# A change to a kernel

A Trainium2 kernel in raw Bass. Each change is traced through the code before it is run; then its result is given, and at the end why.

## The inputs

From the reference program:

~~~python
D_MODEL = 2048
BATCH = 1
SEQ = 512
DEPTH = 1
DEC_BATCH = 8
DEC_SEQ = 4
PAST_LEN = 4096
PAGE_SIZE = 128
D_MIX = D_MODEL
D_GLA = D_MIX // 2
GLA_HEADS = 4
GLA_DK = D_GLA // 2 // GLA_HEADS
GLA_DV = D_GLA // GLA_HEADS
GLA_RANK = 16
GLA_TAU = 16.0
GLA_CHUNK = 64
D_CONV = D_MIX // 4
CONV_W = 3
D_CM = D_MIX // 4
CM_HEADS = 4
CM_HD = D_CM // CM_HEADS
CM_CHUNK = 128
D_FF = ((8 * D_MODEL + 3 * 256 - 1) // (3 * 256)) * 256
EPS = 1e-6
IN_SIZES = (GLA_HEADS * GLA_DK, GLA_HEADS * GLA_DK, D_GLA, D_GLA, GLA_RANK,
            D_CONV, D_CONV, D_CONV, D_CM, D_CM)
D_IN = sum(IN_SIZES)
kernel_name = "hybrid_gla_shortconv_chunkmlp_step"
_drawn_inputs = setup_inputs
def setup_inputs(seed: int = 0) -> dict:
    key = jax.random.key(seed)
    ks = jax.random.split(key, 24)
    nrm = lambda k, s: jax.random.normal(k, s, dtype=jnp.float32)
    return {
        "x_prompt": nrm(ks[0], (BATCH, SEQ, D_MODEL)),
        "x_sample": nrm(ks[1], (DEC_BATCH, DEC_SEQ, D_MODEL)),
        "state_gla": nrm(ks[2], (DEPTH, DEC_BATCH, GLA_HEADS, GLA_DK, GLA_DV)),
        "state_conv": nrm(ks[3], (DEPTH, DEC_BATCH, CONV_W - 1, D_CONV)),
        "norm1_g": 1.0 + 0.05 * nrm(ks[4], (DEPTH, D_MODEL)),
        "w_in": nrm(ks[5], (DEPTH, D_MODEL, D_IN)) * D_MODEL ** -0.5,
        "w_a2": nrm(ks[6], (DEPTH, GLA_RANK, GLA_HEADS * GLA_DK)) * GLA_RANK ** -0.5,
        "b_a": 0.1 * nrm(ks[7], (DEPTH, GLA_HEADS * GLA_DK)),
        "gla_g": 1.0 + 0.05 * nrm(ks[8], (DEPTH, D_GLA)),
        "conv_w": nrm(ks[9], (DEPTH, CONV_W, D_CONV)) * CONV_W ** -0.5,
        "conv_b": 0.01 * nrm(ks[10], (DEPTH, D_CONV)),
        "cm_ln_g": 1.0 + 0.05 * nrm(ks[11], (DEPTH, D_CM)),
        "cm_ln_b": 0.01 * nrm(ks[12], (DEPTH, D_CM)),
        "cm_ws": 0.1 * nrm(ks[13], (DEPTH, CM_HEADS, CM_CHUNK, CM_CHUNK)),
        "cm_bs": 1.0 + 0.1 * nrm(ks[14], (DEPTH, CM_HEADS, CM_CHUNK)),
        "w_out": nrm(ks[15], (DEPTH, D_MIX, D_MODEL)) * D_MIX ** -0.5,
        "norm2_g": 1.0 + 0.05 * nrm(ks[16], (DEPTH, D_MODEL)),
        "w_gate": nrm(ks[17], (DEPTH, D_MODEL, D_FF)) * D_MODEL ** -0.5,
        "w_up": nrm(ks[18], (DEPTH, D_MODEL, D_FF)) * D_MODEL ** -0.5,
        "w_down": nrm(ks[19], (DEPTH, D_FF, D_MODEL)) * D_FF ** -0.5,
        "final_g": 1.0 + 0.05 * nrm(ks[20], (D_MODEL,)),
    }
def setup_inputs(seed=0):
    import zlib
    import numpy as np
    out = dict(_drawn_inputs(seed))
    spreads = {}
    factors = {'gla_g': 3.239, 'conv_b': 8.0, 'cm_ln_b': 5.759, 'cm_bs': 3.194, 'norm2_g': 2.826}
    for name, (base, spread) in spreads.items():
        noise = np.random.default_rng([zlib.crc32(name.encode()), seed]).standard_normal(out[name].shape)
        drawn = base * np.exp(spread * noise) if base else spread * noise
        out[name] = __import__('jax').numpy.asarray(drawn.astype(out[name].dtype))
    for name, factor in factors.items():
        out[name] = (out[name] * factor).astype(out[name].dtype)
    return out
~~~

## The kernel

This version passes the check below. Parts that the changes do not touch are left out, as marked.

~~~python
from contextlib import ExitStack
import concourse.bass as bass
from concourse import mybir
F32 = mybir.dt.float32
F32R = mybir.dt.float32r
I32 = mybir.dt.int32
ALU = mybir.AluOpType
ACT = mybir.ActivationFunctionType
P = 128
D = 2048
KT = D // P
TP = 512
DB, DS = 8, 4
TS = DB * DS
T = TP + TS
QB = P + DS
TH = T // 2
HEADS, DK, DV, RANK = 4, 128, 256, 16
CHUNK = 64
# ... lines 20 to 24 left out
T_Q, T_K, T_CV, T_CU, T_V, T_CONV, T_R, N_IN = 1, 5, 9, 13, 17, 25, 37, 45
HK = KT // 2
CH = HK * P
# ... lines 28 to 39 stand in the diff
C11, C22, C12, C21 = range(4)
PARTS = ((0, 0), (1, 1), (0, 1), (1, 0))
T_OF = (0, 3, 1, 2)
T_LAST = HK - 1
MIX_ORDER = list(range(HK, KT)) + list(range(HK))
# ... lines 45 to 55 left out
BLOCKS = tuple((a * TH + at, skip, w) for a in range(2)
# ... lines 57 to 61 left out
A_KINDS = ("var1", "z", "b", "mu", "var_cm", "vvt", "p", "s", "on")
V_KINDS = A_KINDS + ("kdt", "zc", "vt", "qs")
def mixer_plan():
# ... lines 65 to 70 left out
    order = [piece for c in sorted(plan) for piece in plan[c]]
    return plan, order
class Count:
    def __init__(self):
        self.n = 0
# ... lines 76 to 82 stand in the diff
            return ctx.enter_context(nc.sbuf_tensor(name, shape, dt))
        def sem(name):
            return ctx.enter_context(nc.semaphore(name))
# ... lines 86 to 93 left out
        w_hi = sb("w_hi", [P, RING, CH], F32R)
        w_lo = sb("w_lo", [P, RING, CH], F32R)
# ... lines 96 to 102 left out
        with ExitStack() as late:
            sg_hi = late.enter_context(nc.sbuf_tensor("sg_hi", [P, 3, HK, TH], F32R))
            sg_lo = late.enter_context(nc.sbuf_tensor("sg_lo", [P, 3, HK, TH], F32R))
            hst = late.enter_context(nc.sbuf_tensor("hst", [P, 4, T], F32))
            w_22 = late.enter_context(nc.sbuf_tensor("w_22", [P, CH], F32))
            w_12 = late.enter_context(nc.sbuf_tensor("w_12", [P, CH], F32))
            w_s = late.enter_context(nc.sbuf_tensor("w_s", [P, CH], F32))
        with ExitStack() as states:
# ... lines 111 to 116 stand in the diff
        vs4 = sb("vs4", [P, HEADS * DV], F32R)
        kd4 = sb("kd4", [P, HEADS * DK], F32R)
        S = sb("S", [P, HEADS, DV])
        with nc.sbuf_tensor("alw", [P, KT, P], F32R) as alw:
# ... lines 121 to 139 left out
        mxf = mix[:].rearrange("p k t -> p (k t)")
# ... lines 141 to 155 left out
        acc = [ctx.enter_context(nc.psum_tensor(f"acc{i}", [P, 2, 512], F32)) for i in range(2)]
        g01 = ctx.enter_context(nc.psum_tensor("g01", [P, 2, 512], F32))
        g23 = ctx.enter_context(nc.psum_tensor("g23", [P, 2, 512], F32))
        g = [g01[:, 0, :], g01[:, 1, :], g23[:, 0, :], g23[:, 1, :]]
        w_11, w_21 = w_raw[:, 0, :], w_raw[:, 1, :]
        pa, pb, pc, pd = acc[1], acc[0], g01, g23
        opf_hi, opf_lo = (o[:].rearrange("p k t -> p (k t)").rearrange("p (f k t) -> p f k t", f=4, k=HK)
                          for o in (op_hi, op_lo))
        xg = trf.rearrange("p (i b t) -> p i b t", i=HK, b=4)
        hid = tmp[:].rearrange("p a t -> p (a t)").rearrange("p (b t) -> p b t", b=4)
# ... lines 166 to 169 left out
        w_t = hsf[:, 4 * TH:4 * TH + CH]
# ... lines 171 to 176 stand in the diff
            return acc[t % 2][:, :, 0:TH]
# ... lines 178 to 183 left out
        w_landed = [sem(f"w_landed{i}") for i in range(RAW)]
        hi_ready = sem("hi_ready")
        lo_ready = sem("lo_ready")
# ... lines 187 to 189 left out
        op_h = sem("op_h")
        op_rdy = sem("op_rdy")
        sq_done = sem("sq_done")
        sq_add = sem("sq_add")
        chunk_done = sem("chunk_done")
        acc_free = sem("acc_free")
        inter = sem("inter")
        post_v = sem("post_v")
# ... lines 198 to 210 left out
        mix_done = sem("mix_done")
        s0_split_h = sem("s0_split_h")
        s0_split = sem("s0_split")
# ... lines 214 to 219 stand in the diff
        std_done = sem("std_done")
        rstd_ok = sem("rstd_ok")
        h_out = sem("h_out")
        h_in = [sem(f"h_in{i}") for i in range(BATCHES)]
# ... lines 224 to 228 left out
        t_rdy = sem("t_rdy")
# ... lines 230 to 256 left out
        stored = sem("stored")
        plan, order = mixer_plan()
        def number(piece):
            return order.index(piece) + 1
# ... lines 261 to 271 stand in the diff
            return PAIRS_H[(s - FT) // BATCHES]
        def block_of(s, idx):
            return (w_11, w_s[:], w_s[:], w_12[:], w_11 if s <= FT else w_t, w_s[:], w_22[:])[idx]
# ... lines 275 to 278 left out
        def _(sp):
            def load(slot, src, c, cols=CH):
                if not isinstance(c, int) or c >= 4:
                    sp.wait_ge(hi_ready, c - 3)
                    sp.wait_ge(lo_ready, c - 3)
                sp.dma_start(w_raw[:, slot % RAW, 0:cols], src).then_inc(w_landed[slot % RAW], 16)
# ... lines 285 to 292 left out
            for i in range(2, 8):
                load_x(i)
                if i in (3, 5):
                    load(4 + i // 4, w_in[2 + i // 4], 4 + i // 4)
            for dst, src in ((idn[:], ident), (triu[:], tri), (mA[:], maskA), (mS[2 * TS:], maskS), (bm[:], bmask),
# ... lines 298 to 303 stand in the diff
                sp.wait_ge(post_v, parts(V_KINDS, ("s", i + 2)))
                sp.dma_start(s0_dram(gla_s, i), S0[:, i % 2, :]).then_inc(s0_out[i % 2], 16)
            def load_s0(i, again=0):
                if again and i >= 2:
                    sp.wait_ge(s0_out[i % 2], 16 * (i // 2))
# ... lines 309 to 314 left out
            for c in range(6, C_OUT):
# ... lines 316 to 325 left out
                if c == S_AT[-1] + 8:
                    sp.wait_ge(post_v, parts(V_KINDS, ("p", PAIRS - 1)))
                    sp.dma_start(gla_p.rearrange("h d e -> d h e"), S[:]).then_inc(stored, 16)
                    sp.wait_ge(inter, number(("s", 9)))
# ... lines 330 to 335 stand in the diff
                elif pairs_of(s) == 4:
                    src = w_d4[4 * (s - FT - 2 * BATCHES) + j]
                else:
                    src = w_d3[4 * (s - FT) + j]
                if s == 0:
                    if j < 2:
                        sp.wait_ge(hi_ready, C_ST - 3 + j)
                        sp.wait_ge(lo_ready, C_ST - 3 + j)
# ... lines 344 to 347 left out
                else:
# ... lines 349 to 355 stand in the diff
                for d, t in zip(hf_dram, (hf_hi, hf_lo)):
                    sp.dma_start(d.rearrange("f p j t -> p f j t")[:, :, j, :], t[:].bitcast(F32)).then_inc(hf_out, 16)
            def load_form(c, p):
                j, h, e = PAIR_AT[c], PAIRS_H[c], 4 * (c % 2)
                for d, t in zip(hf_dram, (form_hi, form_lo)):
                    sp.dma_start(t[p][:, e:e + h, :].bitcast(F32), d[HID_FORM[p], :, j:j + h, :])\
# ... lines 362 to 378 stand in the diff
            sp.dma_start(conv_o, cst[:]).then_inc(stored, 16)
            for s in range(1, FT):
# ... lines 381 to 387 stand in the diff
                if s % 2 == 0 and s >= 4:
# ... lines 389 to 391 left out
            sp.wait_ge(hf_out, 32 * PAIRS_H[0])
# ... lines 393 to 458 left out
        def _(act):
            own, took = Count(), Count()
            def chain(ins):
                ins.then_inc(a_own, 1)
                act.wait_ge(a_own, own.up())
# ... lines 464 to 467 left out
            def split_hi(c, slot):
                act.wait_ge(w_landed[slot % RAW], landed(c, slot))
                if not isinstance(c, int) or c >= 6:
                    act.wait_ge(chunk_done, c - 3)
                nc.scalar.copy(w_hi[:, slot % RING, :], w_raw[:, slot % RAW, :]).then_inc(hi_ready, 1)
# ... lines 473 to 560 left out
            def evac(t):
                if T_CV <= t < T_V:
                    j = t - T_CV
                    take()
                    m = mix[:, 12 + j if t < T_CU else 4 + j, :]
                    nc.scalar.activation(m, m, ACT.Gelu).then_inc(gelu_done, 1)
# ... lines 567 to 581 stand in the diff
                if c % 2 and c > 5:
                    evac(c // 2)
# ... lines 584 to 586 left out
                if c == OSQ_AT:
                    act.wait_ge(post_v, parts(V_KINDS, ("s", 9)))
                    act.wait_ge(post_v, parts(V_KINDS, ("p", PAIRS - 1)))
                    out_squares(0)
# ... lines 591 to 599 stand in the diff
                nc.scalar.activation(tmp[:, n % 2, :], src, ACT.Square).then_inc(hsq_done, 1)
# ... lines 601 to 608 stand in the diff
                nc.scalar.copy(sg_hi[:, 1:3, i, :], xg[:, i, 2:4, :]).then_inc(sg_h, 1)
            def last_single_hi(i):
                act.wait_ge(xg_done, KT - 1 + i)
                b = slice(0, 1) if i == 0 else slice(1, 3)
# ... lines 613 to 619 stand in the diff
                return slice(s % 2, s % 2 + 1) if s < FT else slice(0, 2)
            def bank_read(s, piece):
                act.wait_ge(c_read, 4 * s + piece + (1 if s < FT else 5))
            def to_sbuf(out, bank, s, ready):
                nc.scalar.copy(out[:, sides(s)], bank[:, sides(s), 0:TH]).then_inc(ready, 1)
            def seed_d(s):
                bank_read(s, C21)
                nc.scalar.copy(pd[:, sides(s), 0:TH], pb[:, sides(s), 0:TH]).then_inc(seeded_d, 1)
# ... lines 628 to 667 left out
            def finish_part(i):
# ... lines 669 to 674 left out
                act.wait_ge(part_sq, i + 1)
# ... lines 676 to 701 stand in the diff
            form_t_hi(2, 0, HK, 3 * HK + 1)
# ... lines 703 to 746 left out
        def _(pe):
# ... lines 748 to 755 left out
            def chunk(c, slot, t, par, ks, start, stop, rhs_hi=op_hi, rhs_lo=op_lo, ready=None):
                pe.wait_ge(hi_ready, c - 1)
                pe.wait_ge(lo_ready, c - 1)
                if start and not isinstance(t, int) or start and t > 2:
                    pe.wait_ge(acc_free, t - 1)
                for j, k in enumerate(ks):
                    if ready is not None:
                        ready(k)
                    last = products(par, slot, j, k, start and j == 0, stop and j == len(ks) - 1, rhs_hi, rhs_lo)
                last.then_inc(chunk_done, 1)
# ... lines 766 to 801 left out
            def piece(kind, i):
# ... lines 803 to 903 left out
                last.then_inc(inter, 1)
            for c in range(3, C_OUT):
                if c > 3:
                    t, half = c // 2, c % 2
# ... lines 908 to 925 stand in the diff
                pe.wait_ge(lo_ready, c - 1)
                fresh = idx < 2
                for q in sides:
                    out = banks[idx][:, q, 0:TH]
                    at = (q * h if len(sides) > 1 else 0)
                    for j in range(h):
                        if ready is not None:
                            ready(j)
                        w_h = w_hi[:, slot, (at + j) * P:(at + j + 1) * P]
# ... lines 935 to 941 left out
            def quad(c, n, s, first=False, second=False):
                side = (n // NP) % 2
                for idx in range(NP):
# ... lines 945 to 948 left out
                            def ready(j):
                                if j == 0:
                                    pe.wait_ge(sg_rdy, T_LAST)
                                if j == T_LAST:
                                    pe.wait_ge(sg_rdy, T_LAST + 1)
# ... lines 954 to 963 left out
# ... lines 964 to 982 stand in the diff
                        nc.tensor.matmul(pd[:, 0, 0:TH], w_hi[:, C_ST % RING, 0:P], form_hi[0][:, 0, :], start=True,
                                         stop=True, skip_group_check=True)
# ... lines 985 to 1041 left out
        def _(dve):
            own, took = Count(), Count()
            def chain(ins):
                ins.then_inc(v_own, 1)
                dve.wait_ge(v_own, own.up())
            def take():
                dve.wait_ge(a_to_v, took.up())
            def f32(ap):
                return ap.bitcast(F32)
            def split_lo(c, slot):
                dve.wait_ge(hi_ready, c - 1)
                nc.vector.tensor_tensor(w_lo[:, slot % RING, :], w_raw[:, slot % RAW, :],
                                        f32(w_hi[:, slot % RING, :]), ALU.subtract).then_inc(lo_ready, 1)
# ... lines 1055 to 1307 left out
            def evac(t):
# ... lines 1309 to 1324 left out
                elif t < T_R:
# ... lines 1326 to 1333 left out
                    if part == 2:
                        nc.vector.tensor_tensor(mix[:, 8 + i, :], mix[:, 8 + i, :], tmp[:, 0, :], ALU.mult)\
                            .then_inc(mix_done, 1)
                else:
                    i = t - T_R
                    normalised(two(tmp[:, i % 2, :]), acc[t % 2])
                    dve.wait_ge(acc_free, t + 1)
                    dve.nop().then_inc(v_to_a, 1)
# ... lines 1342 to 1358 stand in the diff
                for kind, i in plan.get(c, ()):
                    if kind in V_KINDS:
                        post(kind, i)
                if c == OSQ_AT:
                    out_square_sum(0)
# ... lines 1364 to 1372 stand in the diff
                    dve.wait_ge(h_out, 8 * m - 16)
                nc.vector.tensor_tensor(two(hst[:, m % 4, :]), acc[(N_IN + m) % 2][:, :, 0:TH], two(trunk[:, m, :]),
                                        ALU.add).then_inc(acc_free, 1)
            def add_square(n):
                before = n + 1 if n < KT else n + 2
                dve.wait_ge(hsq_done, n + 1)
                dve.wait_ge(hsq_add, before)
                nc.vector.tensor_tensor(rstd[:], rstd[:], tmp[:, n % 2, :], ALU.add).then_inc(hsq_add, 1)
# ... lines 1381 to 1386 left out
            def forms(i):
                dve.wait_ge(xg_done, 2 * i + 2)
                dve.wait_ge(sg_h, i + 1)
                nc.vector.tensor_tensor(sg_lo[:, 0, i, :], xg[:, i, 0, :], f32(sg_hi[:, 0, i, :]), ALU.subtract)
                nc.vector.tensor_tensor(sg_lo[:, 1:3, i, :], xg[:, i, 2:4, :], f32(sg_hi[:, 1:3, i, :]), ALU.subtract)\
                    .then_inc(sg_rdy, 1)
                dve.wait_ge(sg_rdy, i + 1)
                differences(xg[:, i], t_made, 3 * i)
# ... lines 1395 to 1406 left out
            def form_t_lo(f, at, end, n):
                dve.wait_ge(t_hi, n)
                nc.vector.tensor_tensor(opf_lo[:, f, at:end], xg[:, at:end, T_OF[f], :], f32(opf_hi[:, f, at:end]),
                                        ALU.subtract).then_inc(t_rdy, 1)
# ... lines 1411 to 1510 left out
            def hidden_t_lo(q):
                dve.wait_ge(ht_hi, q // 2 + 1)
                nc.vector.tensor_tensor(hf_lo[:, 3:7, :], hid, f32(hf_hi[:, 3:7, :]), ALU.subtract).then_inc(hf_rdy, 1)
            dve.wait_ge(acc_free, N_IN)
            nc.vector.memset(rstd[:], 0.0).then_inc(hsq_add, 1)
            dve.wait_ge(x_back, 16 * 4)
# ... lines 1517 to 1537 stand in the diff
                    split_lo(c + 4, c + 4)
                else:
                    if c + 4 == C_ST:
                        sum_block(0, 0)
                    block_lo(0, c + 4 - C_ST)
# ... lines 1543 to 1568 stand in the diff
            sum_block(1, 1)
# ... lines 1570 to 1642 left out
            scale(1, pb, range(0, 4, 2))
            diagonal(0, 2)
# ... lines 1645 to 1651 stand in the diff
def kernel(**inputs):
    import numpy as np
# ... lines 1654 to 1658 left out
    def tiles(w):
        k, m = w.shape
        return w.reshape(2, k // P // 2, P, m // P, P).transpose(3, 0, 2, 1, 4).reshape(m // P * 2, P, -1)
    x = np.concatenate([a["x_prompt"].reshape(TP, D), a["x_sample"].reshape(TS, D)])
    w = a["w_in"][0]
    parts, at = [], 0
# ... lines 1665 to 1670 left out
    wo = a["w_out"][0].reshape(KT, P, D)[MIX_ORDER].reshape(D, D)
    def blocks(w):
        k, m = w.shape
        return w.reshape(k // (2 * P), 2, P, m // P, P).transpose(3, 1, 2, 0, 4).reshape(m // P * 2, P, -1)
# ... lines 1675 to 1682 stand in the diff
            (("norm1_g", D), ("norm2_g", D), ("final_g", D), ("gla_g", HEADS * DV), ("conv_w", 512), ("conv_b", 512),
             ("cm_ln_g", 512), ("cm_ln_b", 512)) for j in range(a[n].size // size)]
    ws = a["cm_ws"][0]
    wsbd = np.zeros((TS, 4, TS), ws.dtype)
# ... lines 1687 to 1689 left out
    tri = ((s <= t) & (s // CHUNK == t // CHUNK)) / 16.0
    tri_s = ((s <= t) & (s // DS == t // DS))[:, :TS] / 16.0
    arrays = {
# ... lines 1693 to 1702 stand in the diff
        "wsbd": wsbd,
        "bs": a["cm_bs"][0].reshape(4 * P),
# ... lines 1705 to 1708 left out
        "maskA": np.tile(s % CHUNK <= t[:, :CHUNK], (1, HEADS)).astype(np.int32),
        "maskS": np.tile(((s <= t) & (s // DS == t // DS))[:TS, :TS], (1, HEADS)).astype(np.int32),
# ... lines 1711 to 1725 left out
~~~

## The check

Each version is built for the chip and then run in the instruction-level simulator with its race detector on. The run must end, and the outputs must be finite and agree with the reference within bounds. A version can fail by a data race, a semaphore race, a deadlock, NaN or inf, wrong values, a read of memory that it has not written, or a refusal by the build. The simulator fills memory that was never written with NaN and refuses most reads of bytes that still belong to an earlier tile.

## Change 1, to the kernel above

~~~diff
--- before.py
+++ after.py
@@ -28,12 +28,14 @@
 RING = 4
 RAW = 2
 C_OUT = 2 * N_IN
-C_ST = C_OUT + 2 * KT
 NP = 7
+HP = HK // 2
 PAIRS_H = (3, 3, 4, 4, 4, 4)
 PAIR_AT = tuple(sum(PAIRS_H[:c]) for c in range(len(PAIRS_H)))
 NCH = len(PAIRS_H)
 BATCHES = KT // 4
+C_B = C_OUT + NP * BATCHES
+C_ST = C_B + KT
 NS = FT + NCH * BATCHES
 HID_FORM = (0, 3, 6, 1, 4, 2, 5)
 TAIL = NS - BATCHES
@@ -76,7 +78,7 @@
     def up(self):
         self.n += 1
         return self.n
-def build(nc, xT, w_alr, w_in, w_out, w_gu, w_d4, w_d3, vecs, wa2, wm, wsbd, bs, s0, cbuf, ident, tri, maskA, maskS,
+def build(nc, xT, w_alr, w_in, w_oa, w_out, w_gu, w_d4, w_d3, vecs, wa2, wm, wsbd, bs, s0, cbuf, ident, tri, maskA, maskS,
           bmask, yT, gla_p, gla_s, conv_o, cmv):
     with ExitStack() as ctx:
         def sb(name, shape, dt=F32):
@@ -111,6 +113,10 @@
             s0_hi = states.enter_context(nc.sbuf_tensor("s0_hi", [P, 2, 4 * DV], F32R))
             s0_lo = states.enter_context(nc.sbuf_tensor("s0_lo", [P, 2, 4 * DV], F32R))
             qm = states.enter_context(nc.sbuf_tensor("qm", [P, DB * QB + TS], F32R))
+        with ExitStack() as late:
+            late.enter_context(nc.sbuf_tensor("mix_head", [P, KT, T], F32))
+            fa_hi = late.enter_context(nc.sbuf_tensor("fa_hi", [P, 3, HP, TH], F32R))
+            fa_lo = late.enter_context(nc.sbuf_tensor("fa_lo", [P, 3, HP, TH], F32R))
         mix = sb("mix", [P, KT, T])
         kd = sb("kd", [P, 4, HEADS * DK])
         ov = sb("ov", [3 * TS, HEADS * DV])
@@ -171,6 +177,11 @@
         sq4 = [b.rearrange("p (q t) -> p q t", q=2) for b in (tmp[:, 0, :], tmp[:, 1, :], gate, up)]
         form_hi = (sg_hi[:, 0], opf_hi[:, 0], opf_hi[:, 1], sg_hi[:, 1], opf_hi[:, 2], sg_hi[:, 2], opf_hi[:, 3])
         form_lo = (sg_lo[:, 0], opf_lo[:, 0], opf_lo[:, 1], sg_lo[:, 1], opf_lo[:, 2], sg_lo[:, 2], opf_lo[:, 3])
+        mg = mxf[:, HK * T:].rearrange("p (i b t) -> p i b t", i=HP, b=4)
+        ta_hi, ta_lo = ([o[:, f // 2, HP * (f % 2):HP * (f % 2) + HP] for f in range(4)] for o in (opf_hi, opf_lo))
+        mixform_hi = (fa_hi[:, 0], ta_hi[0], ta_hi[1], fa_hi[:, 1], ta_hi[2], fa_hi[:, 2], ta_hi[3])
+        mixform_lo = (fa_lo[:, 0], ta_lo[0], ta_lo[1], fa_lo[:, 1], ta_lo[2], fa_lo[:, 2], ta_lo[3])
+        aside = hid.rearrange("p (q r) t -> p q r t", q=2)
         h_dram = nc.dram_tensor("h_dram", (P, KT, T), F32).ap()
         hf_dram = [nc.dram_tensor(f"hf_dram{i}", (NP, P, FT // 2, TH), F32).ap() for i in range(2)]
         def accv(t):
@@ -214,6 +225,18 @@
         s0_in = [sem(f"s0_in{i}") for i in range(2)]
         s0_out = [sem(f"s0_out{i}") for i in range(2)]
         x_back = sem("x_back")
+        blk_a_in = [sem(f"blk_a_in{i}") for i in range(4)]
+        fa_h = sem("fa_h")
+        fa_rdy = sem("fa_rdy")
+        ta_made = sem("ta_made")
+        ta_h = sem("ta_h")
+        ta_rdy = sem("ta_rdy")
+        sa_made = sem("sa_made")
+        seeded_a = sem("seeded_a")
+        p5_aside = sem("p5_aside")
+        u1_aside = sem("u1_aside")
+        seeded_da = sem("seeded_da")
+        ca_read = sem("ca_read")
         hsq_done = sem("hsq_done")
         hsq_add = sem("hsq_add")
         var_done = sem("var_done")
@@ -261,11 +284,17 @@
         def parts(kinds, piece):
             return sum(p[0] in kinds for p in order[:number(piece)])
         def landed(c, slot):
-            return c * 8 - 8 * (slot % RAW)
+            return (c if c < C_OUT else c - NP * BATCHES) * 8 - 8 * (slot % RAW)
         def done(n):
             return C_ST + n + 1
         def split(n):
             return C_ST + n - 1
+        def done_a(n):
+            return C_OUT + n + 1
+        def split_a(n):
+            return C_OUT + n - 1
+        def block_a(idx):
+            return (w_11, w_s[:], w_s[:], w_12[:], w_11, w_s[:], w_22[:])[idx]
         def rows(b):
             return trunk[:, 4 * b:4 * b + 4, :].rearrange("p (q r) (t c) -> p q r t c", r=2, t=2)
         def pairs_of(s):
@@ -298,6 +327,18 @@
                              (wa2s, wa2), (wmm, wm), (wsb[:], wsbd), (bsb, bs.partition_broadcast(P)),
                              (cbs[:], cbuf)):
                 sp.dma_start(dst, src).then_inc(mid_in, 16)
+            def load_mix_block(s, j):
+                if s == 0:
+                    if j < 2:
+                        sp.wait_ge(hi_ready, C_OUT - 3 + j)
+                        sp.wait_ge(lo_ready, C_OUT - 3 + j)
+                elif j % 2:
+                    sp.wait_ge(sa_made, 4 * s - 1 + j // 2)
+                    if s == 1 and j == 3:
+                        sp.wait_ge(lo_ready, split_a(3))
+                else:
+                    sp.wait_ge(lo_ready, split_a(NP * (s - 1) + 4 + j))
+                sp.dma_start((w_11, w_21, w_22[:], w_12[:])[j], w_oa[4 * s + j]).then_inc(blk_a_in[j], 16)
             def s0_dram(t, i):
                 return t[i // 2, i % 2]
             def store_s0(i):
@@ -330,6 +371,12 @@
                     for i in range(4):
                         sp.dma_start(trunk[:, 4 * i:4 * i + 4, :], xT[:, 4 * i:4 * i + 4, :]).then_inc(x_back, 16)
                 load(c, w_in[c - 2], c)
+                if c == C_OUT - 4:
+                    sp.wait_ge(stored, 16)
+                    for i in range(2):
+                        sp.wait_ge(s0_out[i], 16 * 4)
+                if c in (C_OUT - 3, C_OUT - 2):
+                    load_mix_block(0, c - C_OUT + 5)
             def load_block(s, j):
                 if s < FT:
                     src = w_gu[4 * s + j]
@@ -349,7 +396,7 @@
                     sp.wait_ge(lo_ready, split(NP * (s - 1) + 4 + j))
                 sp.dma_start((w_11, w_21, w_22[:], w_12[:])[j][:, 0:columns(s)], src).then_inc(blk_in[j], 16)
             def spill_h(i):
-                sp.wait_ge(acc_free, N_IN + 2 * i + 2)
+                sp.wait_ge(acc_free, N_IN + min(2 * i + 3, KT))
                 sp.dma_start(h_dram[:, 2 * i:2 * i + 2, :], hst[:, 2 * (i % 2):2 * (i % 2) + 2, :]).then_inc(h_out, 16)
             def spill_hidden(j):
                 sp.wait_ge(hf_rdy, j + 1)
@@ -362,17 +409,21 @@
                         .then_inc(form_in[p], 16)
             def load_h(b):
                 sp.dma_start(trunk[:, 4 * b:4 * b + 4, :], h_dram[:, 4 * b:4 * b + 4, :]).then_inc(h_in[b], 16)
-            sp.wait_ge(stored, 16)
-            for i in range(2):
-                sp.wait_ge(s0_out[i], 16 * 4)
-            for c in range(C_OUT, C_ST):
-                load(c, w_out[c - C_OUT], c)
-                if c >= C_OUT + 10 and (c - C_OUT - 10) % 4 == 0:
-                    spill_h((c - C_OUT - 10) // 4)
+            load_mix_block(0, 0)
+            load_mix_block(0, 1)
+            for s in range(1, BATCHES):
+                for j in (1, 3, 0, 2):
+                    load_mix_block(s, j)
+            for c in range(C_B, C_ST):
+                load(c, w_out[c - C_B], c)
+                if c >= C_B + 8 and (c - C_B - 8) % 2 == 0:
+                    spill_h((c - C_B - 8) // 2)
                 if c in (C_ST - 4, C_ST - 3):
                     load_block(0, c - C_ST + 6)
             load_block(0, 0)
+            spill_h(4)
             load_block(0, 1)
+            spill_h(5)
             spill_h(6)
             spill_h(7)
             sp.wait_ge(mix_done, 8)
@@ -381,7 +432,7 @@
                 for j in (1, 3, 0, 2):
                     load_block(s, j)
                 if s == 2:
-                    sp.wait_ge(t_rdy, 5)
+                    sp.wait_ge(t_rdy, 9)
                     sp.wait_ge(h_out, 16 * HK)
                     load_h(0)
                     load_h(1)
@@ -567,15 +618,59 @@
                 elif t >= T_R:
                     silu(t - T_R)
             def op_hi_tile(k):
-                act.wait_ge(mix_done, 8 if k < 8 else k + 1)
+                act.wait_ge(mix_done, k + 1)
+                act.wait_ge(chunk_done, C_OUT)
                 nc.scalar.copy(op_hi[:, k, :], mix[:, MIX_ORDER[k], :]).then_inc(op_h, 1)
+            def mix_single_hi():
+                act.wait_ge(mix_done, 8)
+                act.wait_ge(post_v, parts(V_KINDS, order[-1]))
+                act.wait_ge(inter, number(order[-1]))
+                act.wait_ge(stored, 16)
+                for i in range(2):
+                    act.wait_ge(s0_out[i], 16 * 4)
+                nc.scalar.copy(fa_hi[:, 0], mg[:, :, 0, :])
+                nc.scalar.copy(fa_hi[:, 1:3], mg[:, :, 2:4, :].rearrange("p i b t -> p b i t")).then_inc(fa_h, 1)
+            def mix_t_hi(f):
+                act.wait_ge(chunk_done, C_OUT - 1)
+                act.wait_ge(ta_made, 3)
+                nc.scalar.copy(ta_hi[f], mg[:, :, T_OF[f], :]).then_inc(ta_h, 1)
+            def seed_da(s):
+                nc.scalar.copy(pd[:, :, 0:TH], pb[:, :, 0:TH]).then_inc(seeded_da, 1)
+            def mix_block_hi(s, idx):
+                n = NP * s + idx
+                act.wait_ge(chunk_done, done_a(n - 4))
+                if idx == 1 and s >= 1:
+                    act.wait_ge(ca_read, 4 * (s - 1))
+                    seed_da(s - 1)
+                if idx == 4:
+                    act.wait_ge(acc_free, N_IN)
+                    if s:
+                        act.wait_ge(ca_read, 4 * (s - 1) + C22 + 1)
+                    nc.scalar.copy(pb[:, :, 0:TH], pa[:, :, 0:TH]).then_inc(seeded_a, 1)
+                if idx == 5:
+                    if s:
+                        act.wait_ge(ca_read, 4 * (s - 1) + C12 + 1)
+                    else:
+                        act.wait_ge(mix_done, KT)
+                    nc.scalar.copy(aside[:, :, 1, :], pc[:, :, 0:TH]).then_inc(p5_aside, 1)
+                if idx == 6:
+                    nc.scalar.copy(aside[:, :, 0, :], pb[:, :, 0:TH]).then_inc(u1_aside, 1)
+                if idx in (0, 3, 6):
+                    act.wait_ge(blk_a_in[(0, 0, 0, 3, 0, 0, 2)[idx]], 16 * (s + 1))
+                else:
+                    act.wait_ge(sa_made, 4 * s + (0, 1, 2, 0, 3, 4, 0)[idx])
+                nc.scalar.copy(w_hi[:, (C_OUT + n) % RING, :], block_a(idx)).then_inc(hi_ready, 1)
             for c in range(3, C_OUT):
                 act.wait_ge(chunk_done, c + 1)
-                if c == C_OUT - 1:
-                    evac(c // 2)
-                    for k in range(HK, KT):
-                        op_hi_tile(k)
-                    split_hi(c + 4, c + 4)
+                if c >= C_OUT - 4:
+                    if c % 2:
+                        evac(c // 2)
+                    mix_block_hi(0, c + 4 - C_OUT)
+                    if c == C_OUT - 4:
+                        mix_single_hi()
+                    if c == C_OUT - 2:
+                        for f in range(4):
+                            mix_t_hi(f)
                     continue
                 if c == 5:
                     early(qT[:, 1, :], accv(2))
@@ -591,9 +686,6 @@
                 split_hi(c + 4, c + 4)
                 if c + 2 in QS_AT:
                     split_s0_hi(QS_AT.index(c + 2))
-                if c == C_OUT - 2:
-                    for k in range(HK):
-                        op_hi_tile(k)
             def square(src, n):
                 if n >= 2:
                     act.wait_ge(hsq_add, n if n < KT else n + 1)
@@ -601,8 +693,6 @@
             def residual_out(m):
                 act.wait_ge(acc_free, N_IN + m + 1)
                 nc.scalar.mul(trunk[:, m, :], hst[:, m % 4, :], vec[:, V_G2 + m:V_G2 + m + 1]).then_inc(xg_done, 1)
-                if m < KT - 2:
-                    square(hst[:, m % 4, :], m)
             def single_hi(i):
                 act.wait_ge(xg_done, 2 * i + 2)
                 nc.scalar.copy(sg_hi[:, 0, i, :], xg[:, i, 0, :])
@@ -613,7 +703,7 @@
                 t = slice(0, 1) if i == 0 else slice(2, 4)
                 nc.scalar.copy(sg_hi[:, b, T_LAST, :], xg[:, T_LAST, t, :]).then_inc(sg_h, 1)
             def form_t_hi(f, at, end, made):
-                act.wait_ge(chunk_done, C_ST - 1 if f < 2 else C_ST)
+                act.wait_ge(chunk_done, C_B if f < 2 else C_ST)
                 act.wait_ge(t_made, made)
                 nc.scalar.copy(opf_hi[:, f, at:end], xg[:, at:end, T_OF[f], :]).then_inc(t_hi, 1)
             def sides(s):
@@ -676,26 +766,45 @@
                 for q in range(2):
                     m = KT - 4 + 2 * q + r
                     nc.scalar.mul(y[:, q, :], y[:, q, :], vec[:, V_GF + m:V_GF + m + 1]).then_inc(y_scaled, 1)
+            for s in range(BATCHES):
+                for idx in range(NP):
+                    if s or idx >= 4:
+                        mix_block_hi(s, idx)
+                    if s == 1:
+                        op_hi_tile(HK + idx)
+                    if s == 2 and idx == 0:
+                        op_hi_tile(KT - 1)
             load_tables(ACT.Sqrt)
-            for c in range(C_OUT, C_ST):
+            split_hi(C_B, C_B)
+            act.wait_ge(chunk_done, done_a(NP * BATCHES - 3))
+            act.wait_ge(ca_read, 4 * (BATCHES - 1))
+            seed_da(BATCHES - 1)
+            for c in range(C_B + 1, C_B + 4):
+                act.wait_ge(chunk_done, c - 3)
+                split_hi(c, c)
+            for c in range(C_B, C_ST):
                 act.wait_ge(chunk_done, c + 1)
-                i, s = divmod(c - C_OUT, 4)
-                if c == C_ST - 2:
-                    form_t_hi(0, 0, HK, 3 * T_LAST + 1)
-                if s % 2:
-                    residual_out(2 * i + s // 2)
-                if c in (C_ST - 3, C_ST - 1):
-                    last_single_hi(int(c == C_ST - 1))
+                m = c - C_B
+                residual_out(m)
+                if m >= KT - 2:
+                    last_single_hi(m - KT + 2)
                 if c + 4 < C_ST:
                     split_hi(c + 4, c + 4)
                 else:
                     block_hi(0, c + 4 - C_ST)
-                if s == 0 and i:
-                    single_hi(i - 1)
-                if c == C_ST - 3:
-                    square(hst[:, 2, :], KT - 2)
-                if c == C_ST - 2:
-                    form_t_hi(1, 0, T_LAST, 3 * T_LAST)
+                if m < KT - 1:
+                    square(hst[:, m % 4, :], m)
+                if m % 2 and m < KT - 2:
+                    single_hi(m // 2)
+                if m == 10:
+                    form_t_hi(0, 0, 4, 3 * 4)
+                    form_t_hi(1, 0, 4, 3 * 4)
+                if m == 13:
+                    form_t_hi(0, 4, 6, 3 * 6)
+                    form_t_hi(1, 4, 6, 3 * 6)
+                if m == KT - 2:
+                    form_t_hi(1, 6, T_LAST, 3 * T_LAST)
+                    form_t_hi(0, 6, HK, 3 * T_LAST + 1)
             form_t_hi(1, T_LAST, HK, 3 * T_LAST + 3)
             block_hi(0, 4)
             square(hst[:, 3, :], KT - 1)
@@ -908,18 +1017,51 @@
                     chunk(c, c, t, t, range(HK * half, HK * (half + 1)), half == 0, half == 1)
                 for kind, i in plan.get(c, ()):
                     piece(kind, i)
-            def op_ready(base):
-                def ready(k):
-                    if k % 2 == 0:
-                        pe.wait_ge(op_rdy, base + k + 2)
-                return ready
-            with pe.Fori(0, KT // 2) as i:
+            banks = (pa, pc, pb, pa, pb, pc, pd)
+            def mix_product(s, idx):
+                n = NP * s + idx
+                slot = (C_OUT + n) % RING
+                pe.wait_ge(hi_ready, C_OUT + n - 1)
+                pe.wait_ge(lo_ready, C_OUT + n - 1)
+                for q in range(2):
+                    out = banks[idx][:, q, 0:TH]
+                    for j in range(HP):
+                        at = (q * HP + j) * P
+                        w_h, w_l = w_hi[:, slot, at:at + P], w_lo[:, slot, at:at + P]
+                        x_h, x_l = mixform_hi[idx][:, j, :], mixform_lo[idx][:, j, :]
+                        for i, (w, x) in enumerate(((w_h, x_h), (w_h, x_l), (w_l, x_h))):
+                            last = nc.tensor.matmul(out, w, x, start=idx < 2 and j == 0 and i == 0,
+                                                    stop=j == HP - 1 and i == 2, skip_group_check=True)
+                last.then_inc(chunk_done, 1)
+            pe.wait_ge(fa_rdy, 1)
+            for s in range(BATCHES):
+                for idx in range(NP):
+                    if idx == 0 and s == 0:
+                        pe.wait_ge(acc_free, N_IN - 1)
+                        pe.wait_ge(hi_ready, C_OUT - 1)
+                        for q in range(2):
+                            nc.tensor.matmul(pd[:, q, 0:TH], w_hi[:, C_OUT % RING, 0:P], mixform_hi[0][:, 0, :],
+                                             start=True, stop=True, skip_group_check=True)
+                    elif idx == 0:
+                        pe.wait_ge(ca_read, 4 * (s - 1) + C11 + 1)
+                    elif idx == 1 and s:
+                        pe.wait_ge(ca_read, 4 * (s - 1) + C12 + 1)
+                    elif idx == 2:
+                        pe.wait_ge(seeded_a, s + 1)
+                    elif idx == 4:
+                        pe.wait_ge(u1_aside, s + 1)
+                    elif idx == 5:
+                        pe.wait_ge(p5_aside, s + 1)
+                    elif idx == 6:
+                        pe.wait_ge(seeded_da, s + 1)
+                    if s == 0 and idx in (1, 2, 4, 6):
+                        pe.wait_ge(ta_rdy, (1, 2, 4, 6).index(idx) + 1)
+                    mix_product(s, idx)
+            pe.wait_ge(op_rdy, KT + HK)
+            with pe.Fori(0, KT // 4) as i:
                 for s in range(4):
-                    half = s % 2
-                    chunk(i * 4 + (C_OUT + s), C_OUT + s, i * 2 + (N_IN + s // 2), N_IN + s // 2,
-                          range(HK * half, HK * (half + 1)), half == 0, half == 1,
-                          ready=op_ready(KT) if s < 2 else None)
-            banks = (pa, pc, pb, pa, pb, pc, pd)
+                    pe.wait_ge(ca_read, 4 * (BATCHES - 1) + (C11, C22)[s % 2] + 1)
+                    chunk(i * 4 + (C_B + s), C_B + s, i * 4 + (N_IN + s), N_IN + s, range(HK, KT), True, True)
             def product(c, n, sides, h, e=0, ready=None):
                 slot, idx = (C_ST + n) % RING, n % NP
                 pe.wait_ge(hi_ready, c - 1)
@@ -964,19 +1106,17 @@
                     if second and idx == 1:
                         pe.wait_ge(std_done, 1)
                     if first and idx == 1:
-                        pe.wait_ge(t_rdy, 1)
+                        pe.wait_ge(t_rdy, 6)
                     if first and idx == 2:
                         def ready(j):
-                            if j == 0:
-                                pe.wait_ge(t_rdy, 2)
                             if j == T_LAST:
-                                pe.wait_ge(t_rdy, 3)
+                                pe.wait_ge(t_rdy, 7)
                     if first and idx in (3, 5):
                         pe.wait_ge(sg_rdy, T_LAST + 2)
                     if first and idx == 4:
-                        pe.wait_ge(t_rdy, 4)
+                        pe.wait_ge(t_rdy, 8)
                     if first and idx == 6:
-                        pe.wait_ge(t_rdy, 5)
+                        pe.wait_ge(t_rdy, 9)
                     if first and idx == 0:
                         pe.wait_ge(hi_ready, C_ST - 1)
                         pe.wait_ge(sg_rdy, 1)
@@ -1342,17 +1482,85 @@
                     dve.wait_ge(silu_r, i + 1)
                     nc.vector.tensor_tensor(mix[:, i, :], mix[:, i, :], tmp[:, i % 2, :], ALU.mult)\
                         .then_inc(mix_done, 1)
+            def mix_block_lo(s, idx):
+                n = NP * s + idx
+                slot = (C_OUT + n) % RING
+                dve.wait_ge(hi_ready, split_a(n))
+                nc.vector.tensor_tensor(w_lo[:, slot, :], block_a(idx), f32(w_hi[:, slot, :]), ALU.subtract)\
+                    .then_inc(lo_ready, 1)
+            def mix_sum(s, i):
+                if i == 0:
+                    dve.wait_ge(blk_a_in[1], 16 * (s + 1))
+                    dve.wait_ge(blk_a_in[2], 16 * (s + 1))
+                    if s:
+                        dve.wait_ge(lo_ready, split_a(NP * s - 2))
+                    out, x, y, op = w_s, w_21, w_22, ALU.add
+                elif i == 1:
+                    dve.wait_ge(lo_ready, split_a(NP * s + 1))
+                    out, x, y, op = w_s, w_s, w_11, ALU.subtract
+                elif i == 2:
+                    out, x, y, op = w_11, w_11, w_21, ALU.subtract
+                else:
+                    dve.wait_ge(blk_a_in[3], 16 * (s + 1))
+                    dve.wait_ge(lo_ready, split_a(NP * s + 2))
+                    out, x, y, op = w_s, w_12, w_s, ALU.subtract
+                nc.vector.tensor_tensor(out[:, :], x[:, :], y[:, :], op).then_inc(sa_made, 1)
+            def mix_forms():
+                dve.wait_ge(fa_h, 1)
+                nc.vector.tensor_tensor(fa_lo[:, 0], mg[:, :, 0, :], f32(fa_hi[:, 0]), ALU.subtract)
+                for b in (1, 2):
+                    last = nc.vector.tensor_tensor(fa_lo[:, b], mg[:, :, b + 1, :], f32(fa_hi[:, b]), ALU.subtract)
+                last.then_inc(fa_rdy, 1)
+                dve.wait_ge(fa_rdy, 1)
+                nc.vector.tensor_tensor(mg[:, :, 0:2, :], mg[:, :, 1::2, :], mg[:, :, 0:2, :], ALU.subtract)\
+                    .then_inc(ta_made, 1)
+                dve.wait_ge(ta_made, 1)
+                nc.vector.tensor_tensor(mg[:, :, 3, :], mg[:, :, 3, :], mg[:, :, 0, :], ALU.subtract).then_inc(ta_made, 1)
+                dve.wait_ge(ta_made, 2)
+                nc.vector.tensor_tensor(mg[:, :, 2, :], mg[:, :, 2, :], mg[:, :, 3, :], ALU.subtract).then_inc(ta_made, 1)
+            def mix_t_lo(f):
+                dve.wait_ge(ta_h, f + 1)
+                nc.vector.tensor_tensor(ta_lo[f], mg[:, :, T_OF[f], :], f32(ta_hi[f]), ALU.subtract).then_inc(ta_rdy, 1)
+            def mix_outputs(s, piece):
+                y = rows(s)
+                dve.wait_ge(chunk_done, done_a(NP * s + (3, 4, 5, 6)[piece]))
+                if piece == C11:
+                    out, bank = y[:, :, 0, 0, :], pa
+                elif piece == C22:
+                    dve.wait_ge(seeded_da, s + 1)
+                    out, bank = y[:, :, 1, 1, :], pb
+                elif piece == C12:
+                    out, bank = y[:, :, 0, 1, :], pc
+                else:
+                    out, bank = y[:, :, 1, 0, :], pd
+                nc.vector.tensor_tensor(out, out, bank[:, :, 0:TH], ALU.add).then_inc(ca_read, 1)
+            def mix_summands(s):
+                y = rows(s)
+                dve.wait_ge(ca_read, 4 * s + C22 + 1)
+                dve.wait_ge(u1_aside, s + 1)
+                dve.wait_ge(p5_aside, s + 1)
+                chain(nc.vector.tensor_tensor(y[:, :, :, 1, :], y[:, :, :, 1, :], aside, ALU.add))
             def op_lo_tile(k):
-                dve.wait_ge(op_h, KT + k + 1)
+                dve.wait_ge(op_h, HK + k + 1)
                 nc.vector.tensor_tensor(op_lo[:, k, :], mix[:, MIX_ORDER[k], :], f32(op_hi[:, k, :]), ALU.subtract)\
                     .then_inc(op_rdy, 1)
             for c in range(3, C_OUT):
                 dve.wait_ge(chunk_done, c + 1)
-                if c == C_OUT - 1:
-                    evac(c // 2)
-                    for k in range(HK, KT):
-                        op_lo_tile(k)
-                    split_lo(c + 4, c + 4)
+                if c >= C_OUT - 4:
+                    if c % 2:
+                        evac(c // 2)
+                    if c == C_OUT - 4:
+                        mix_sum(0, 0)
+                    mix_block_lo(0, c + 4 - C_OUT)
+                    if c == C_OUT - 4:
+                        mix_forms()
+                    if c == C_OUT - 3:
+                        mix_sum(0, 1)
+                        mix_sum(0, 2)
+                    if c == C_OUT - 2:
+                        mix_sum(0, 3)
+                        for f in range(4):
+                            mix_t_lo(f)
                     continue
                 if c % 2 and c > 5:
                     evac(c // 2)
@@ -1364,9 +1572,6 @@
                 split_lo(c + 4, c + 4)
                 if c + 2 in QS_AT:
                     split_s0_lo(QS_AT.index(c + 2))
-                if c == C_OUT - 2:
-                    for k in range(HK):
-                        op_lo_tile(k)
             def residual(m):
                 dve.wait_ge(acc_free, N_IN + m)
                 if m % 2 == 0 and m >= 4:
@@ -1517,21 +1722,51 @@
             dve.wait_ge(stored, 16)
             for i in range(2):
                 dve.wait_ge(s0_out[i], 16 * 4)
-            for c in range(C_OUT, C_ST):
+            for s in range(BATCHES):
+                for idx in range(NP):
+                    if idx == 0 and s:
+                        mix_outputs(s - 1, C11)
+                    if idx == 1 and s:
+                        mix_outputs(s - 1, C12)
+                    if idx == 2 and s:
+                        mix_outputs(s - 1, C21)
+                    if s or idx >= 4:
+                        mix_block_lo(s, idx)
+                    if idx == 0 and s:
+                        mix_outputs(s - 1, C22)
+                        mix_sum(s, 0)
+                        mix_summands(s - 1)
+                    if idx == 1 and s:
+                        mix_sum(s, 1)
+                        mix_sum(s, 2)
+                    if idx == 3 and s:
+                        mix_sum(s, 3)
+                    if s == 1:
+                        op_lo_tile(HK + idx)
+                    if s == 2 and idx == 0:
+                        op_lo_tile(KT - 1)
+            last = BATCHES - 1
+            split_lo(C_B, C_B)
+            mix_outputs(last, C11)
+            split_lo(C_B + 1, C_B + 1)
+            mix_outputs(last, C22)
+            mix_summands(last)
+            split_lo(C_B + 2, C_B + 2)
+            mix_outputs(last, C12)
+            split_lo(C_B + 3, C_B + 3)
+            mix_outputs(last, C21)
+            dve.wait_ge(ca_read, 4 * BATCHES)
+            for c in range(C_B, C_ST):
                 dve.wait_ge(chunk_done, c + 1)
-                i, s = divmod(c - C_OUT, 4)
-                m = 2 * i + s // 2
-                if c == C_ST - 2:
-                    form_t_lo(0, 0, HK, 1)
-                if s % 2:
-                    residual(m)
-                if m == KT - 2 and s % 2:
+                m = c - C_B
+                residual(m)
+                if m == KT - 2:
                     dve.wait_ge(acc_free, N_IN + KT - 1)
                     dve.nop().then_inc(c_read, 1)
-                if c == C_ST - 1:
+                if m == KT - 1:
                     break
-                if c == C_ST - 3:
-                    forms(i - 1)
+                if m == KT - 2:
+                    forms(m // 2 - 1)
                     last_single_lo(0)
                     last_difference(0, 1, 0, 1)
                 if c + 4 < C_ST:
@@ -1543,26 +1778,35 @@
                     if c + 4 == C_ST + 1:
                         sum_block(0, 1)
                         sum_block(0, 2)
-                if s == 1 and i and c < C_ST - 3:
-                    forms(i - 1)
-                if s % 2 == 0 and m:
+                if m:
                     add_square(m - 1)
+                if m % 2 == 0 and 0 < m < KT - 2:
+                    forms(m // 2 - 1)
+                if m == 10:
+                    form_t_lo(0, 0, 4, 1)
+                    form_t_lo(1, 0, 4, 2)
+                if m == 13:
+                    form_t_lo(0, 4, 6, 3)
+                    form_t_lo(1, 4, 6, 4)
+                if m == KT - 2:
+                    form_t_lo(1, 6, T_LAST, 5)
+                    form_t_lo(0, 6, HK, 6)
             dve.wait_ge(acc_free, N_IN + KT)
             dve.nop().then_inc(c_read, 7)
-            form_t_lo(1, 0, T_LAST, 2)
             last_single_lo(1)
             last_difference(1, 3, 1, 2)
             last_difference(3, 3, 0, 3)
             last_difference(2, 2, 3, 4)
-            form_t_lo(1, T_LAST, HK, 3)
+            form_t_lo(1, T_LAST, HK, 7)
             block_lo(0, 3)
             block_lo(0, 4)
             sum_block(0, 3)
-            form_t_lo(2, 0, HK, 4)
+            form_t_lo(2, 0, HK, 8)
             block_lo(0, 5)
+            add_square(KT - 2)
             add_square(KT - 1)
             block_lo(0, 6)
-            form_t_lo(3, 0, HK, 5)
+            form_t_lo(3, 0, HK, 9)
             block_lo(1, 0)
             sum_block(1, 0)
             block_lo(1, 1)
@@ -1645,7 +1889,7 @@
             scale(1, pb, range(4, NV_OUT, 2))
             dve.wait_ge(factor_psum, 3)
             scale(0, pc, range(0, NV_OUT, 2))
-INS = ("xT", "w_alr", "w_in", "w_out", "w_gu", "w_d4", "w_d3", "vecs", "wa2", "wm", "wsbd", "bs", "s0", "cbuf",
+INS = ("xT", "w_alr", "w_in", "w_oa", "w_out", "w_gu", "w_d4", "w_d3", "vecs", "wa2", "wm", "wsbd", "bs", "s0", "cbuf",
        "ident", "tri", "maskA", "maskS", "bmask")
 OUTS = (("yT", (P, KT, T)), ("gla_p", (HEADS, DK, DV)), ("gla_s", (HEADS, 2, P, 4 * DV)),
         ("conv_o", (P, 4, 2 + 2 * DB)), ("cmv", (P, 4, TS)))
@@ -1675,8 +1919,7 @@
     gu = np.stack([a["w_gate"][0].reshape(D, FT, P), a["w_up"][0].reshape(D, FT, P)], axis=2).reshape(D, 2 * DFF)
     wgu = blocks(gu)[np.arange(4 * FT).reshape(FT, 4)[:, [0, 2, 3, 1]].reshape(-1)]
     wd = a["w_down"][0].reshape(FT // 2, 2, P, BATCHES, 2, 2, P)
-    def down_blocks(c):
-        part = wd[PAIR_AT[c]:PAIR_AT[c] + PAIRS_H[c]]
+    def down_blocks(part):
         y = np.stack([part[:, k, :, :, :, r, :] for r, k in ((0, 0), (1, 0), (1, 1), (0, 1))])
         return y.transpose(3, 0, 2, 4, 1, 5).reshape(4 * BATCHES, P, -1)
     cols = [feature_major(a[n].reshape(-1, size))[:, :, j] for n, size in
@@ -1693,10 +1936,11 @@
         "xT": feature_major(x),
         "w_alr": wal.reshape(KT, P, RANK).transpose(1, 0, 2),
         "w_in": win,
-        "w_out": tiles(wo),
+        "w_oa": down_blocks(wo[:D // 2].reshape(HP, 2, P, BATCHES, 2, 2, P)),
+        "w_out": tiles(wo)[1::2],
         "w_gu": wgu,
-        "w_d4": np.concatenate([down_blocks(c) for c in range(2, NCH)]),
-        "w_d3": np.concatenate([down_blocks(c) for c in range(2)]),
+        "w_d4": np.concatenate([down_blocks(wd[PAIR_AT[c]:PAIR_AT[c] + PAIRS_H[c]]) for c in range(2, NCH)]),
+        "w_d3": np.concatenate([down_blocks(wd[PAIR_AT[c]:PAIR_AT[c] + PAIRS_H[c]]) for c in range(2)]),
         "vecs": np.concatenate(cols, axis=1),
         "wa2": np.concatenate([a["w_a2"][0], a["w_a2"][0], a["b_a"][:1]]),
         "wm": ws.transpose(2, 0, 1).reshape(P, 4 * P),
~~~

### Trace

1. Hunks in order. Constants: HK=8, KT=16, TH=272, T=544, C_OUT=90, NP=7, HP=4, BATCHES=4, C_B=118, C_ST=134 (was 122), N_IN=45.
- New input w_oa; buffers fa_hi, fa_lo [P,3,4,272] in a freed scope behind a mix_head spacer.
- Views mg (mix tiles 8..15), ta_hi/ta_lo (opf[:,0:2], op tiles 0..7), aside (tmp).
- 15 new semaphores; landed shifted by 28; done_a, split_a, block_a.
- SP: load_mix_block, moved stored/s0_out waits, new spill_h threshold and order, t_rdy 9.
- ACT: mix_single_hi, mix_t_hi, mix_block_hi, seed_da, new w_out loop, square moved.
- PE: mix_product on pa, pc, pb, pd; w_out chunks over ks 8..15 only; t_rdy renumbered.
- DVE: mix_sum, mix_forms, mix_outputs, mix_summands, op_lo_tile wait, new loops.
- Host: w_oa, `tiles(wo)[1::2]`.

2. Counters. `hi_ready >= c-1` means chunk c is split; `chunk_done >= c+1` means chunk c is done. Mix n is chunk 90+n, split_a(n)=89+n, done_a(n)=91+n. landed(118,118)=90*8=720, the old value for c=90; landed(119,119)=91*8-8=720. The mix loads use blk_a_in, so w_landed continues without a gap.

3. Space and aliasing. The new scope holds 16*544*4=34816 bytes plus 2*13056, total 60928, and is freed before mix is allocated. It is smaller than the late scope that holds sg (sg alone 52224, plus hst 8704 and three 4096 blocks). fa spans 34816..60928, over sg_lo's tail and hst (52224..60928). w_22 starts exactly at 60928, clear of fa. hst is first written in residual(0), after `chunk_done >= 119`, when all mix products have read fa. fa also covers kd and what follows; mix_single_hi waits on post_v and inter of the last piece, stored and s0_out. The sizes of states buffers are partly left out.

4. w_22 and w_12 loads at c=87, 88 (j=2, 3) follow `stored >= 16` and `s0_out >= 64` at c=86. They overlay buffers allocated after mix: kd is 8192 bytes from 34816, ov 4096, vs4 4096, kd4 2048, S 4096, ending at 57344. What lies past 60928 is left out. load(87) has waited `lo_ready >= 84`, so DVE is past iteration c=81.

5. SP w_11/w_21 loads. j=0, s=0 waits hi and lo ≥87, which is chunk 88, slot 0; j=1 waits 88, chunk 89, slot 1. For s=1: j=1 waits `sa_made >= 3` (w_21 readers are sums 0 and 2); j=3 waits sa_made 4 and split_a(3); j=0 waits split_a(4); j=2 waits split_a(6). For s=2, j=3 waits only sa_made 8; mix_sum(1,3) follows mix_block_lo(1,3) on DVE, which itself waited hi_ready split_a(10). That chain covers ACT's read through a waited semaphore. DVE's own earlier read is same-queue read then signal, in FIFO order. Closed.

6. load(118) writes w_11: waits hi/lo ≥115, which is mix n=26; last w_11 reader is n=25. load(119) writes w_21: lo ≥116, later on DVE than mix_sum(3,2). Ordered.

7. In-place mix_sum. i=2 writes w_11 directly after i=1 reads w_11 on DVE, with no wait. Did ACT's read of w_11 (idx 0) finish? i=1 waited `lo_ready >= split_a(7s+1)`, which implies hi of n=7s+1, later than idx 0 on ACT. i=2 reads w_21: blk_a_in[1] was waited in i=0. It reads w_11: ACT waited blk_a_in[0] before hi idx 0. i=3 reads w_s written by i=1: lo of idx 2 depends on hi idx 2, which waited sa_made 4s+2. The i=1 read then i=2 write is a write after read on VectorE with no wait between them; the Trainium skill (VectorE: DVE Perf Modes) warns about read after write on one engine, which this pair is not, and is silent on write after read.

8. Deadlock at c=86..89. DVE c=86: mix_sum(0,0) waits blk_a_in[1], which SP loads after load(89) and lo ≥88. Split of chunk 89 happens at c=85 (split c+4), so it is available. ACT c=86: mix_block_hi(0,0) waits chunk_done 87, met, then mix_single_hi waits `mix_done >= 8`, from conv evac, long past. DVE mix_forms waits fa_h. At c=88 mix_t_hi waits chunk_done 89 (chunk 88 done). Does chunk 89 still read op tiles 0..7? Chunk 89 is half 1, ks 8..15; ta occupies opf[:,0:2], 2*8*272 = 8*544 elements, tiles 0..7. No overlap. op_hi_tile(8..15) waits chunk_done 90.

9. op counters. Before: 16 op_h, 16 op_rdy earlier (old wait KT+k+1 at k=0 is 17). New first tile k=8 waits HK+9=17. PE waits op_rdy 24 after 8 tiles. MIX_ORDER[8..15] are mix tiles 0..7, mix_done k+1 as before.

10. PSUM seeding, s=0. pa=acc[1]: tile 43 uses acc[1], PE waits acc_free 44; tile 44 uses acc[0]=pb. ACT at idx 4 waits chunk_done done_a(0) and `acc_free >= 45`, then copies pa to pb. PE idx 2 (start False) accumulates on the seed; bits in pb are set by tile 44's columns 0:272. pd gets dummy start matmuls. PE idx 3 writes pa after waiting seeded_a at idx 2. Idx 5: pc copied after done_a(1); aside lives in tmp, freed by `mix_done >= 16`. Idx 6: pb copied after done_a(2); PE idx 4 waits u1_aside. Can ACT reach idx 6 before PE needs idx 4? It needs done_a(2) and blk_a_in[2] only after the copy. No cycle.

11. seed_da(0) runs in mix_block_hi(1,1), n=8, after done_a(4): pb is final. PE idx 6 waits seeded_da 1. ACT must first pass mix_block_hi(1,0): done_a(3), blk_a_in[0] ≥32, needing lo split_a(4). But SP order is j=1,3,0: sa_made 3, 4 and split_a(3), all met. op_hi_tile(8) waits mix_done 9. No cycle. DVE reads pb (C22) after seeded_da, so ACT and DVE do not share that bank. seed_da(s-1) writes pd after `ca_read >= 4(s-1)`, C21 of s-2. ca_read order is C11, C22, C12, C21: in the loop C11 at idx 0, C22 at idx 0, C12 idx 1, C21 idx 2. Matches.

12. DVE progress. mix_outputs(0,C12) at s=1 idx 1 waits done_a(5), needing lo 5, done. C21 at idx 2 waits done_a(6), needing seeded_da, ACT (1,1) first: met before its sa_made 5 wait. C22 precedes mix_sum(1,0) and waits seeded_da 1, issued ahead of that wait. Live.

13. trunk and aside. mix_summands writes y[:,:,:,1,:] after ca_read C22, chained; C12 then adds to y[..0,1]. aside overwrite at (s,5) waits C12 of s-1, issued after the chained summand. DVE reads pa (C11 of s-1) while ACT copies pa at (s,4): ACT waited done_a(7s), and PE idx 0 waited C11. DVE's C12 read of pc precedes PE idx 1. x_back is waited before the first mix_outputs.

14. tmp reuse. square(0) writes tmp[:,0] after `acc_free >= 46`, residual(0) after `ca_read >= 16`. Summands done. square(m) for m≥2 waits hsq_add m; add_square(m-2) at DVE m-1 gives it. Is tmp 4*272 elements, with memset hsq_add 1? add_square(0) waits 1. Fine.

15. hst ring. spill_h(i) waits acc_free 45+2i+3. residual(4) waits h_out 16; spill_h(0) is issued after load(126), which needs hi 123 (chunk 124, split at ACT m=2). Live. residual(4) overwrites hst[0], read by ACT's residual_out(0) and square(0): add_square(0) waited hsq_done. residual(12) needs h_out 80: spill_h(4) follows load_block(0,0), waiting hi/lo 131 (chunk 132, split at m=10), and j=2,3 loads whose waits are left out. residual(14) needs spill_h(5) after lo 132 (m=11). spill_h(5) waits acc_free 58, residual(12). Live. Two spills in flight on h_out: spill(i+1) waits acc_free through residual(2i+4), which waited h_out 16(i+1). That explains the 2i+3 shift: 45+2(i+1)+3 counts residual(2i+4). Ordered.

16. form_t_hi(0/1) writes tiles 0..7 after chunk_done 118, mix n=27, last ta reader. At m=10 ACT waits t_made 12, forms(3) at DVE m=8; m=13 needs forms(5), DVE m=12; m=14 needs forms(6) and last_difference, DVE m=14. t_rdy 6..9 match the order. single_hi and forms write sg over mix and fa after chunk 119; op_lo reads done by op_rdy 24.

17. Forecast. Each wait traced closes. The riskiest access is fa over kd and what follows, closed by the waits in mix_single_hi; next, the early w_22/w_12 loads over unprinted buffers. A pass is forecast.

Verdict before the run: it passes the check (chance of passing: 66 in 100).

### Result

The version passed the check. It also gave the right result on a Trainium2 chip.

## Why change 1 passed

A near version failed with a semaphore race:

~~~text
SemaphoreRace: DVE (I-17461) waits for semaphore $167 h_out >= 16, which can be met by SP (I-450) (incremented it to 16) and also by SP (I-458) (incremented it to 32): on hardware the wait may pass after either.
~~~

From that version to this one:

~~~diff
--- before.py
+++ after.py
@@ -397,5 +397,5 @@
                 sp.dma_start((w_11, w_21, w_22[:], w_12[:])[j][:, 0:columns(s)], src).then_inc(blk_in[j], 16)
             def spill_h(i):
-                sp.wait_ge(acc_free, N_IN + 2 * i + 2)
+                sp.wait_ge(acc_free, N_IN + min(2 * i + 3, KT))
                 sp.dma_start(h_dram[:, 2 * i:2 * i + 2, :], hst[:, 2 * (i % 2):2 * (i % 2) + 2, :]).then_inc(h_out, 16)
             def spill_hidden(j):
@@ -417,11 +417,12 @@
             for c in range(C_B, C_ST):
                 load(c, w_out[c - C_B], c)
-                if c >= C_B + 7 and (c - C_B - 7) % 2 == 0:
-                    spill_h((c - C_B - 7) // 2)
+                if c >= C_B + 8 and (c - C_B - 8) % 2 == 0:
+                    spill_h((c - C_B - 8) // 2)
                 if c in (C_ST - 4, C_ST - 3):
                     load_block(0, c - C_ST + 6)
             load_block(0, 0)
+            spill_h(4)
+            load_block(0, 1)
             spill_h(5)
-            load_block(0, 1)
             spill_h(6)
             spill_h(7)
~~~

The weak place is `h_out`, one semaphore for all eight spills. `residual(m)` waits `h_out >= 8 * m - 16` for even m from 4, before it overwrites a slot of `hst`. The Trainium skill (DMA: Bandwidth & Descriptors) gives the rule: with two DMAs in flight on one semaphore, the later one's increments can fill the count before the earlier one has landed. The message agrees.

In the near version `spill_h(1)` waited `acc_free >= 49`, which is `residual(3)`, and followed `load(125 + 2)`, whose `lo_ready >= 124` comes at m=3. Neither wait lies behind `residual(4)`'s wait for 16. Each spill adds 16, so the increments to 16 and to 32 are those of spills 0 and 1.

With `N_IN + min(2 * i + 3, KT)`, spill 1 waits 50, which `residual(4)` posts only after its wait has passed. The same holds through spill 6 (60, `residual(14)`, wait for 96). Spill 7 is capped at 61 and may overlap spill 6, but the next printed wait is `16 * HK` = 128, the full total. The second hunk moves the spills one load later, so spills 1 to 4 are also ordered by `lo_ready`.

The kernel before the change has `2 * i + 2` too. Its printed waits also stop one DVE iteration short; it passed the check all the same.

The trace in hindsight. Step 15 decided it: it tied the `2 * i + 3` threshold to the shared `h_out` count. One statement there is false for the last spill: "spill(i+1) waits acc_free through residual(2i+4)". For spill 7 the cap gives 45+16 = 61, which is `residual(15)`. Spills 6 and 7 can overlap, and the wait for 128 closes that case.

Step 3 is also wrong that "The sizes of states buffers are partly left out": the diff prints `s0_hi`, `s0_lo` and `qm` whole. Step 4's "What lies past 60928 is left out" overlooks the printed `alw`, whose 8192 bytes after `S` reach 65536 in the trace's own layout; only the buffers allocated later are left out. Steps 3 and 4 rested on a guessed common base address and on unprinted buffers. Step 8 (`mix_done`), step 14 (the size of `tmp`) and step 15 (the waits of the j=2,3 loads) rested on left-out lines. The pass settles those doubts for the simulated run. Step 17 ranked the aliasing above `h_out`, where the near version broke.

To carry over. When a loop is retimed and several DMAs increment one semaphore that is waited on at intermediate counts, check for each trip that the next DMA is issued only after a signal posted behind the previous count's wait, or after the increments which that wait counts, including the capped last trip.
